# A change to a kernel

A Trainium2 kernel in Tile. Each change is traced through the code before it is run; then its result is given, and at the end why.

## The inputs

From the reference program:

~~~python
D_MODEL = 1024
BATCH = 1
SEQ = 1024
DEPTH = 1
DSA_PATTERNS = ((128, 1), (512, 4), (2048, 16))
DSA_GROUPS = 3
DSA_HEADS = 8
DSA_HEAD_DIM = 64
DSA_WIDTH = DSA_HEADS * DSA_HEAD_DIM
DSA_BLOCK = 128
ROPE_THETA = 10000.0
GDN_HEADS = 8
GDN_KEY_DIM = 64
GDN_VAL_DIM = 64
GDN_K_WIDTH = GDN_HEADS * GDN_KEY_DIM
GDN_V_WIDTH = GDN_HEADS * GDN_VAL_DIM
GDN_CONV = 4
GDN_CHUNK = 64
NORM_EPS = 1e-6
IN_SIZES = (
    DSA_GROUPS * 3 * DSA_WIDTH,
    DSA_WIDTH,
    2 * GDN_K_WIDTH + GDN_V_WIDTH,
    GDN_V_WIDTH,
    GDN_HEADS,
    GDN_HEADS,
    D_MODEL,
    D_MODEL,
)
IN_WIDTH = sum(IN_SIZES)
kernel_name = 'hybrid_dilated_attn_gated_deltanet_block'
_drawn_inputs = setup_inputs
def setup_inputs(seed: int = 0) -> dict:
    key = jax.random.key(seed)
    ks = jax.random.split(key, 12)
    f32 = jnp.float32
    x = jax.random.normal(ks[0], (BATCH, SEQ, D_MODEL), f32)
    norm_w = 1.0 + 0.05 * jax.random.normal(ks[1], (DEPTH, D_MODEL), f32)
    w_in = jax.random.normal(ks[2], (DEPTH, D_MODEL, IN_WIDTH), f32) * D_MODEL ** -0.5
    conv_w = jax.random.normal(ks[3], (DEPTH, GDN_CONV, 2 * GDN_K_WIDTH + GDN_V_WIDTH), f32) * GDN_CONV ** -0.5
    a_log = jnp.log(jax.random.uniform(ks[4], (DEPTH, GDN_HEADS), f32, 1.0, 16.0))
    dt_bias = 0.5 * jax.random.normal(ks[5], (DEPTH, GDN_HEADS), f32)
    gdn_norm_w = 1.0 + 0.05 * jax.random.normal(ks[6], (DEPTH, GDN_VAL_DIM), f32)
    w_up_a = jax.random.normal(ks[7], (DEPTH, DSA_WIDTH, D_MODEL), f32) * DSA_WIDTH ** -0.5
    w_up_b = jax.random.normal(ks[8], (DEPTH, GDN_V_WIDTH, D_MODEL), f32) * GDN_V_WIDTH ** -0.5
    w_out = jax.random.normal(ks[9], (DEPTH, D_MODEL, D_MODEL), f32) * D_MODEL ** -0.5
    final_norm_w = 1.0 + 0.05 * jax.random.normal(ks[10], (D_MODEL,), f32)
    return {'x': x, 'norm_w': norm_w, 'w_in': w_in, 'conv_w': conv_w, 'a_log': a_log,
            'dt_bias': dt_bias, 'gdn_norm_w': gdn_norm_w, 'w_up_a': w_up_a, 'w_up_b': w_up_b,
            'w_out': w_out, 'final_norm_w': final_norm_w}
def setup_inputs(seed=0):
    import zlib
    import numpy as np
    out = dict(_drawn_inputs(seed))
    spreads = {}
    factors = {'gdn_norm_w': 3.654}
    for name, (base, spread) in spreads.items():
        noise = np.random.default_rng([zlib.crc32(name.encode()), seed]).standard_normal(out[name].shape)
        drawn = base * np.exp(spread * noise) if base else spread * noise
        out[name] = jnp.asarray(drawn.astype(out[name].dtype))
    for name, factor in factors.items():
        out[name] = (out[name] * factor).astype(out[name].dtype)
    return out
~~~

## The kernel

This version passes the check below. Parts that the changes do not touch are left out, as marked.

~~~python
from contextlib import ExitStack
import numpy as np
import concourse.bass as bass
import concourse.tile as tile
from concourse import mybir
from concourse._compat import with_exitstack
F32 = mybir.dt.float32
F16 = mybir.dt.float16
BF16 = mybir.dt.bfloat16
AF = mybir.ActivationFunctionType
ALU = mybir.AluOpType
AX = mybir.AxisListType
PSUM = bass.MemoryType.PSUM
S = 1024
D = 1024
KT = 8
EPS = 1e-6
H_SCALE = 16.0
W_SCALE = 256.0
P_SCALE = 1.0 / (H_SCALE * W_SCALE)
NEG = -1.0e30
U_ATT = 0
U_GDN = 18
U_Z = 24
U_GATE = 28
N_UNITS = 36
RUNS = 32
SOLVE_LATER = 1500
ATT_LEAD = 6
ATT_PACE = (2, 2, 1)
ATT_PACE_LAST = (2, 1, 1)
V_LAG = 14
K_LAG = 4
PACE = (3, 2, 3)
def att_unit(g, hs, what):
    return U_ATT + (g * 2 + hs) * 3 + what
def gdn_unit(hb, what):
    return U_GDN + hb * 3 + what
@with_exitstack
def hybrid_block(ctx: ExitStack, tc: tile.TileContext, A, dbg=None):
    nc = tc.nc
    V, SC, PE, GP = nc.vector, nc.scalar, nc.tensor, nc.gpsimd
    def dump(name, ap):
        if dbg and name in dbg:
            nc.sync.dma_start(out=dbg[name], in_=ap)
    def STT(out, in0, scalar, in1, op0, op1, eng=None):
        (eng or V).scalar_tensor_tensor(out, in0, scalar, in1, op0=op0, op1=op1)
    def TT(out, in0, in1, op, eng=None):
        (eng or V).tensor_tensor(out, in0, in1, op)
    ctx.enter_context(tc.manual_schedule(engines={nc.tensor.engine}))
    base = ctx.enter_context(tc.tile_pool(name="base", bufs=1))
    ps = ctx.enter_context(tc.tile_pool(name="ps", bufs=1, space=PSUM))
    def bank(tag, bufs):
        return ps.tile([128, 512], F32, name=f"ps_{tag}", tag=tag, bufs=bufs)
    start = [ctx.enter_context(ExitStack()) for _ in range(2)]
    wst = ctx.enter_context(tc.tile_pool(name="wst", bufs=1))
    sp = start[0].enter_context(tc.tile_pool(name="start", bufs=1))
    spr = start[1].enter_context(tc.tile_pool(name="startr", bufs=1, side="right"))
    xs = [(sp if i < 2 else spr).tile([128, KT, 256], F32, name=f"xs{i}") for i in range(4)]
    def load_x(i):
        for c in range(2):
            nc.sync.dma_start(out=xs[i][:, 4 * c:4 * c + 4], in_=A["xT"][i, :, 4 * c:4 * c + 4])
    load_x(0)
    cons = base.tile([128, A["cons"].shape[1]], F32, name="cons")
    nc.sync.dma_start(out=cons, in_=A["cons"])
    off = [0]
    def part(n):
        off[0] += n
        return cons[:, off[0] - n:off[0]]
    ident = part(128)
    later = part(128)
    upto = part(128)
    ones = part(128)
    half_ind = part(2)
# ... lines 75 to 81 left out
    hide_b = base.tile([128, 64], BF16, name="hide_b")
    ident_b = base.tile([128, 128], BF16, name="ident_b")
    cw = base.tile([128, 12, 4], F32, name="cw")
# ... lines 85 to 87 left out
    epsc = base.tile([128, 1], F32, name="epsc")
    V.memset(epsc, EPS)
    onec = base.tile([128, 1], F32, name="onec")
    V.memset(onec, 1.0)
    h_hi = base.tile([128, KT, S], F16, name="h_hi", tag="h_hi")
    h_lo = base.tile([128, KT, S], F16, name="h_lo", tag="h_lo")
    nw16 = base.tile([128, KT], F32, name="nw16")
    V.tensor_scalar(nw16, normw, H_SCALE, None, op0=ALU.mult)
    first = base.tile([128, 1], F32, name="first")
    SC.activation(first, epsc, AF.Sqrt)
    def load_w(src, c, n=256, eng=None):
        st = wst.tile([128, 4, n], F32, name="wstage", tag="wstage", bufs=2)
        (eng or nc.gpsimd).dma_start(out=st, in_=src[:, 4 * c:4 * c + 4])
        return st
    def w_hi(st, hi, c):
        SC.activation(hi[:, 4 * c:4 * c + 4], st, AF.Copy, scale=W_SCALE)
    def w_lo(st, hi, lo, c):
        STT(lo[:, 4 * c:4 * c + 4], st, W_SCALE, hi[:, 4 * c:4 * c + 4], ALU.mult, ALU.subtract)
    def split_w(src, hi, lo):
        for c in range(2):
            with tc.high_priority():
                st = load_w(src, c, hi.shape[2])
                w_hi(st, hi, c)
                w_lo(st, hi, lo, c)
    def unit_tiles():
        return [wst.tile([128, KT, 256], F16, name=n, tag=n, bufs=2) for n in ("whi", "wlo")]
    def load_unit(src):
        with tc.high_priority():
            hi, lo = unit_tiles()
        split_w(src, hi, lo)
        return hi, lo
    def mm3_steps(out, w, mov, ks=range(KT), first=True, last=True):
        wh, wl = w
        mh, ml = mov
        ks = list(ks)
        for i, k in enumerate(ks):
            PE.matmul(out, lhsT=wh(k), rhs=mh(k), start=first and i == 0, stop=False, skip_group_check=True)
            PE.matmul(out, lhsT=wh(k), rhs=ml(k), start=False, stop=False, skip_group_check=True)
            PE.matmul(out, lhsT=wl(k), rhs=mh(k), start=False, stop=last and i == len(ks) - 1,
                      skip_group_check=True)
            yield
    def mm3(*a, **kw):
        for _ in mm3_steps(*a, **kw):
            pass
    def proj(w, ct, hf, out):
        hi, lo = w
        p = bank("mm", 3)
        cs, ts = slice(ct * 128, ct * 128 + 128), slice(hf * 512, hf * 512 + 512)
        n = 0
        for _ in mm3_steps(p, (lambda k: hi[:, k, cs], lambda k: lo[:, k, cs]),
                           (lambda k: h_hi[:, k, ts], lambda k: h_lo[:, k, ts])):
            n += 1
            if n == KT:
                out(p)
            yield
    class Feed:
        def __init__(self):
            self.units, self.done, self.cur, self.late, self.now = [], set(), None, [], 0
        def add(self, name, src, gen):
            self.units.append((name, src, gen))
        def later(self, n, fn):
            self.late.append((self.now + n, fn))
        def step(self):
            if self.cur is None:
                if len(self.done) == len(self.units):
                    return False
                _, src, gen = self.units[len(self.done)]
                self.cur, self.left = gen(load_unit(src)), RUNS
            next(self.cur)
            self.left -= 1
            if self.left == 0:
                assert next(self.cur, "end") == "end"
                self.done.add(self.units[len(self.done)][0])
                self.cur = None
            self.now += 1
            due = [fn for n, fn in self.late if n <= self.now]
            self.late = [x for x in self.late if x[0] > self.now]
            for fn in due:
                fn()
            return True
        def tick(self, n, limit=None):
            for _ in range(n):
                if limit in self.done or not self.step():
                    break
        def until(self, name):
            while name not in self.done:
                assert self.step()
        def run(self, main, limit=None):
            for n in main:
                self.tick(n, limit)
    feed = Feed()
    rr = base.tile([128, 8], F32, name="rr")
    diag = base.tile([128, 2, 128], F32, name="diag", tag="diag", bufs=1)
    def add_squares(i, acc, c):
        eng = V if i == 0 else GP
        for k in (4 * c, 4 * c + 2):
            dst = acc if k == 0 else sp.tile([128, 2, 256], F32, name="sq", tag="sq", bufs=2)
            SC.activation(dst, xs[i][:, k:k + 2], AF.Square)
            if k:
                TT(acc, acc, dst, ALU.add, eng)
        if c:
            TT(acc[:, 0], acc[:, 0], acc[:, 1], ALU.add, eng)
    def new_acc():
        return sp.tile([128, 2, 256], F32, name="acc", tag="acc", bufs=1)
    def rstd(i, acc):
        pr = bank("G", 2)
        for tt in range(2):
            PE.matmul(pr[:, tt:tt + 1], lhsT=acc[:, 0, tt * 128:tt * 128 + 128], rhs=ones[:, 0:1],
                      start=(tt == 0), stop=True, skip_group_check=True)
        r = rr[:, 2 * i:2 * i + 2]
        SC.activation(r, pr[:, 0:2], AF.Sqrt, bias=epsc, scale=1.0 / D)
        V.reciprocal(r, r)
        TT(diag, ident[:, None, :].to_broadcast([128, 2, 128]), r[:, :, None].to_broadcast([128, 2, 128]), ALU.mult)
    def spread(i):
        pb = bank("G", 2)
        PE.matmul(pb[:, :256], lhsT=ones, rhs=diag.rearrange("p a b -> p (a b)"), start=True, stop=True)
        return pb
    def scale_x(i, pb, c, eng=None):
        for k in range(4 * c, 4 * c + 4):
            x = xs[i][:, k]
            STT(x, x, nw16[:, k:k + 1], pb[:, :256], ALU.mult, ALU.mult, eng)
    def split_h(i, c, n=4):
        for k in range(4 * c, 4 * c + 4, n):
            x, hl = xs[i][:, k:k + n], [h[:, k:k + n, i * 256:i * 256 + 256] for h in (h_hi, h_lo)]
            SC.copy(hl[0], x)
            TT(hl[1], x, hl[0], ALU.subtract)
    def quarter(p, w, ct, i):
        cs, ts = slice(ct * 128, ct * 128 + 128), slice(i * 256, i * 256 + 256)
        mm3(p[:, i % 2 * 256:i % 2 * 256 + 256], (lambda k: w[0][:, k, cs], lambda k: w[1][:, k, cs]),
            (lambda k: h_hi[:, k, ts], lambda k: h_lo[:, k, ts]), first=(i % 2 == 0))
    src = [A["w"][att_unit(2, 0, i)] for i in range(2)]
# ... lines 219 to 251 left out
        for ct in range(2):
# ... lines 253 to 274 left out
    o4 = ctx.enter_context(tc.tile_pool(name="o4", bufs=1))
    oT = {}
    def new_oT(br, ct, pool):
        oT[br, ct] = pool.tile([128, S], F32, name=f"oT{br}{ct}", tag=f"oT{br}", bufs=5)
    dram = {}
# ... lines 280 to 282 left out
    kp_ = ctx.enter_context(ExitStack())
    kp = kp_.enter_context(tc.tile_pool(name="keys", bufs=1, side="right"))
    kT = [kp.tile([128, 16, 64], F32, name=f"kT{c}") for c in range(4)]
    att = ctx.enter_context(ExitStack())
    ap = att.enter_context(tc.tile_pool(name="att", bufs=1, side="right"))
    ropex = ctx.enter_context(ExitStack())
    ropex.enter_context(tc.tile_pool(name="gap", bufs=1)).tile([128, 512], F32, name="gap")
    rp = ropex.enter_context(tc.tile_pool(name="rope", bufs=1))
    tabs = rp.tile([128, 2, S], F32, name="tabs")
    nc.sync.dma_start(out=tabs, in_=A["tabs"])
    amask = ap.tile([128, 384], F32, name="amask")
    nc.sync.dma_start(out=amask, in_=A["amask"])
    DIL = (1, 4, 8)
    def rope_evict(p, ct, offset=None):
        with tc.high_priority(offset=offset):
            x = rp.tile([128, 512], F32, name="rx", tag=f"rx{ct}", bufs=2)
            SC.copy(x, p)
        return x
    def rope_half(g, pt, hf, ab, offset=0):
        d = DIL[g]
        ts = slice(hf * 512, hf * 512 + 512)
        with tc.high_priority(offset=offset):
            cos, sin = tabs[:, 0, ts], tabs[:, 1, ts]
            for n, (u, v, op) in (("A", (0, 1, ALU.subtract)), ("B", (1, 0, ALU.add))):
                t1 = rp.tile([128, 512], F32, name="rt1", tag="rt1", bufs=1)
                t2 = rp.tile([128, 512], F32, name="rt2", tag="rt2", bufs=1)
                TT(t1, ab[u], cos, ALU.mult)
                TT(t2, ab[v], sin, ALU.mult)
                o = rp.tile([128, 512], F32, name="ro", tag="ro", bufs=2)
# ... lines 312 to 318 left out
    def rope_out(pt, pieces):
        with tc.high_priority():
            for name, dst in pieces:
                for hd in range(4):
                    for o in dst(hd):
                        nc.sync.dma_start(out=o, in_=pt[name][32 * hd:32 * hd + 32])
    def rope_tiles():
        return {n: rp.tile([128, S], F16, name=f"pc{n}", tag=f"pc{n}", bufs=1) for n in ("Ah", "Al", "Bh", "Bl")}
    def rope_unit(g, tiles, what):
        def gen(w):
            pt = rope_tiles()
            pieces = pieces_of(tiles(), what)
            for hf in range(2):
                ab = []
                def out(p):
                    ab.append(rope_evict(p, len(ab)))
                    if len(ab) == 2:
                        rope_half(g, pt, hf, ab)
                        if hf == 1:
                            rope_out(pt, pieces)
                for ct in range(2):
                    yield from proj(w, ct, hf, out)
        return gen
    def rope_first(g, ws, pieces):
        pts = [rope_tiles(), {}]
        for n in "AB":
            both = ap.tile([128, 2, S], F16, name=f"pk{n}", tag="Vh" if n == "A" else "Vl", bufs=2)
# ... lines 346 to 348 left out
        ab = [q, [bank("S", 2), bank("S", 2)]]
# ... lines 350 to 356 left out
    def qk_tiles():
        return (ap.tile([128, 4, S], F16, name="Qs", tag="Qs", bufs=2),
                ap.tile([128, 4, S], F16, name="Ks", tag="Ks", bufs=2),
                ap.tile([128, 2, S], F16, name="Kl", tag="Kl", bufs=2))
    def pieces_of(tiles, what):
        Q, K, Kl = tiles[:3]
        def qrow(base_even, base_odd):
            return lambda hd: [Q[b:b + 32, hd] for b in [base_even if hd % 2 == 0 else base_odd]]
        if what == 0:
            return [("Ah", qrow(0, 64)), ("Bh", qrow(32, 96)), ("Al", qrow(64, 0)), ("Bl", qrow(96, 32))]
        return [
            ("Ah", lambda hd: [K[0:32, hd], K[64:96, hd]]),
            ("Bh", lambda hd: [K[32:64, hd], K[96:128, hd]]),
            ("Al", lambda hd: [Kl[64 * (hd % 2):64 * (hd % 2) + 32, hd // 2]]),
            ("Bl", lambda hd: [Kl[64 * (hd % 2) + 32:64 * (hd % 2) + 64, hd // 2]]),
        ]
    def tok(g, h, k, j):
        if g == 0:
            return h[:, k, j * 128:j * 128 + 128]
        if g == 1:
            return h[:, k].rearrange("p (n r) -> p r n", r=4)[:, j // 2, 128 * (j % 2):128 * (j % 2) + 128]
        return h[:, k].rearrange("p (n r) -> p r n", r=8)[:, j]
    def v_unit(g, tiles):
        def gen(w):
            wh, wl = w
            Vh = ap.tile([128, 8, 256], F16, name="Vh", tag="Vh", bufs=2)
            Vl = ap.tile([128, 8, 256], F16, name="Vl", tag="Vl", bufs=2)
            tiles().extend([Vh, Vl])
            for jj in range(4):
                p = bank("mm", 3)
                for u in range(2):
                    j = 2 * jj + u
                    for i, _ in enumerate(mm3_steps(
                            p[:, u * 256:u * 256 + 256], (lambda k: tok(g, h_hi, k, j), lambda k: tok(g, h_lo, k, j)),
                            (lambda k: wh[:, k], lambda k: wl[:, k]), first=(u == 0))):
                        if u == 1 and i == KT - 1:
                            with tc.high_priority():
                                vh = Vh[:, 2 * jj:2 * jj + 2].rearrange("p a b -> p (a b)")
                                vl = Vl[:, 2 * jj:2 * jj + 2].rearrange("p a b -> p (a b)")
                                SC.activation(vh, p, AF.Copy, scale=H_SCALE * P_SCALE)
                                STT(vl, p, H_SCALE * P_SCALE, vh, ALU.mult, ALU.subtract)
                        if i % 2:
                            yield
        return gen
    cexp = 0.125 / (H_SCALE * H_SCALE)
    def att_run(g, hs, ts, pace):
# ... lines 403 to 405 left out
        def blocks(j):
            if g == 2:
                return [j]
            first = j == 0 if g == 0 else j % 2 == 0
            return [j] if first else [j - 1, j]
        def scores(s):
# ... lines 412 to 415 left out
            if par == 0:
                osbs[j] = ap.tile([128, 264], F32, name="osb", tag="osb", bufs=3)
# ... lines 418 to 429 left out
            P = ap.tile([128, 2, 256], F32, name="sm", tag="sm", bufs=2)
# ... lines 431 to 439 left out
        def turn(s):
            nk = len(blocks(steps[s][0]))
            P = Ps.pop(s)
# ... lines 443 to 448 left out
            th = ap.tile([128, 512], F16, name="th", tag="th", bufs=2)
            tl = ap.tile([128, 512], F16, name="tl", tag="tl", bufs=2)
# ... lines 451 to 497 left out
    def combine(hs, j, osb):
        rows = slice(j * 128, j * 128 + 128)
        og = ap.tile([128, 2, 264], F32, name="og", tag="og", bufs=2)
        for i, g in enumerate((1, 2)):
            nc.sync.dma_start(out=og[:, i], in_=dram[g, hs][rows])
        md = ap.tile([128, 3, 8], F32, name="md", tag="md", bufs=2)
        V.tensor_copy(md[:, 0], osb[:, 256:264])
        V.tensor_copy(md[:, 1:3], og[:, :, 256:264])
        sml = ap.tile([128, 3, 4], F32, name="sml", tag="sml", bufs=2)
        f = ap.tile([128, 3, 4], F32, name="f", tag="f", bufs=2)
        mx = ap.tile([128, 3, 4], F32, name="mx", tag="mx", bufs=2)
# ... lines 509 to 511 left out
        SC.activation(f, sml, AF.Exp, scale=-1.0)
# ... lines 513 to 517 left out
        def hv(x):
            return x.rearrange("p (h v) -> p h v", v=64)
        for i, src in ((1, og[:, 0, :256]), (2, og[:, 1, :256]), (0, osb[:, :256])):
            TT(hv(src), hv(src), f[:, i, :, None].to_broadcast([128, 4, 64]), ALU.mult)
        acc = ap.tile([128, 256], F32, name="acc", tag="acc", bufs=2)
        TT(acc, og[:, 0, :256], og[:, 1, :256], ALU.add)
        TT(acc, acc, osb[:, :256], ALU.add)
        def turn_out():
            pt = bank("G", 2)
            for c in range(2):
                PE.transpose(pt[:, c * 128:c * 128 + 128], acc[:, c * 128:c * 128 + 128], ident)
            for c in range(2):
                SC.copy(oT["a", 2 * hs + c][:, rows], pt[:, c * 128:c * 128 + 128])
        return turn_out
    wba = wst.tile([128, 4, 256], F32, name="wba", tag="wstage", bufs=2)[:, 0, :128].rearrange("p (k c) -> p k c", c=16)
    nc.gpsimd.dma_start(out=wba, in_=A["w_ba"])
    wbas = base.tile([128, KT, 32], F16, name="wbas", tag="diag", bufs=1)
    SC.activation(wbas[:, :, 0:16], wba, AF.Copy, scale=W_SCALE)
    STT(wbas[:, :, 16:32], wba, W_SCALE, wbas[:, :, 0:16], ALU.mult, ALU.subtract)
    sig = {}
    gsp = {}
    gpool = [rp, "ro"]
    def gate_unit(i, out):
        br, u = ("a", i) if i < 4 else ("b", i - 4)
        def gen(w):
            for c in range(2):
                for hf in range(2):
                    def take(p):
                        with tc.high_priority():
                            out(br, 2 * u + c, hf, p)
                    yield from proj(w, c, hf, take)
        feed.add(("gate", i), A["w"][U_GATE + i], gen)
    def gate_spill(br, dt, hf, p):
        if hf == 0:
            gsp[br, dt] = tc.dram_tile([128, S], F32, name=f"gsp{br}{dt}")
        t = gpool[0].tile([128, 512], F32, name="gst", tag=gpool[1], bufs=2)
        SC.activation(t, p, AF.Tanh, scale=0.5 * P_SCALE)
        nc.sync.dma_start(out=gsp[br, dt][:, hf * 512:hf * 512 + 512], in_=t)
    def gate_keep(pool, tag, bufs):
        def f(br, dt, hf, p):
            if hf == 0:
                sig[br, dt] = pool().tile([128, S], F32, name=f"sg{br}{dt}", tag=tag, bufs=bufs)
            SC.activation(sig[br, dt][:, hf * 512:hf * 512 + 512], p, AF.Tanh, scale=0.5 * P_SCALE)
        return f
    sets = [(g, hs) for g in (2, 1, 0) for hs in range(2)]
    tiles = {}
    def tiles_of(s):
        def get():
            if s not in tiles:
                tiles[s] = list(qk_tiles())
            return tiles[s]
        return get
    for s in sets:
        src = [A["w"][att_unit(*s, i)] for i in range(3)]
# ... lines 572 to 591 left out
    pp_ = pctx.enter_context(tc.tile_pool(name="gpre", bufs=1))
    gpool[:] = pp_, "gst"
    def conv_unit(hb, what, dst_of, then=None):
        def gen(w):
            for c in range(2):
                cidx = 4 * what + 2 * hb + c
                dst = dst_of(c)
                last = []
                for hf in range(2):
                    def take(p):
                        with tc.high_priority():
                            xc = pp_.tile([128, 515], F32, name="xc", tag="xc", bufs=2)
                            if hf == 0:
                                V.memset(xc[:, 0:3], 0.0)
                            else:
                                V.tensor_copy(xc[:, 0:3], last[0][:, 512:515])
                            SC.copy(xc[:, 3:515], p)
                            a = pp_.tile([128, 512], F32, name="ca", tag="ca", bufs=2)
                            SC.activation(a, p, AF.Copy, scale=cw[:, cidx, 3:4])
                            for j in (2, 1, 0):
                                STT(a, xc[:, j:j + 512], cw[:, cidx, j:j + 1], a, ALU.mult, ALU.add)
                            th = pp_.tile([128, 512], F32, name="cth", tag="cth", bufs=1)
                            SC.activation(th, a, AF.Tanh)
                            STT(dst[:, 8 * hf:8 * hf + 8].rearrange("p c i -> p (c i)"), th, 1.0, a,
                                ALU.add, ALU.mult)
                        last.append(xc)
                        if hf == 1 and then:
                            then(c, dst)
                    yield from proj(w, c, hf, take)
# ... lines 621 to 623 left out
    for hb in range(2):
        conv_unit(hb, 1, lambda c, hb=hb: kT[2 * hb + c])
    ba = pp_.tile([128, 8, 16], F32, name="ba")
# ... lines 627 to 638 left out
    beta = kp.tile([128, 8, 8], F32, name="beta")
    gg = kp.tile([128, 8, 8], F32, name="gg")
    tmpa = pp_.tile([128, 8, 8], F32, name="tmpa")
    SC.activation(beta, ba[:, :, 0:8], AF.Exp, scale=-1.0)
    V.tensor_scalar(beta, beta, 1.0, None, op0=ALU.add)
# ... lines 644 to 646 left out
    SC.activation(tmpa, tmpa, AF.Exp, scale=-1.0)
    SC.activation(tmpa, tmpa, AF.Ln, bias=onec)
    STT(gg, gg, 0.0, tmpa, ALU.max, ALU.add)
    ea = pp_.tile([128, 8], F32, name="ea")
    SC.activation(ea, alog, AF.Exp)
    STT(gg, gg, -1.0, ea[:, None, :].to_broadcast([128, 8, 8]), ALU.mult, ALU.mult)
    eG = kp.tile([128, 8, 8], F32, name="eG")
    eGl = kp.tile([128, 8, 8], F32, name="eGl")
    dec = kp.tile([128, 8, 2, 4], F32, name="dec")
# ... lines 656 to 660 left out
    gx = pp_.tile([128, 8, 2, 8], F32, name="gx")
    for c2 in range(2):
        V.tensor_scalar(gx[:, :, c2], gg, half_ind[:, c2:c2 + 1], None, op0=ALU.mult)
    ones64 = pp_.tile([128, 64], F32, name="ones64")
# ... lines 665 to 676 left out
    for ct in range(4):
        dump(f"oTa{ct}", oT["a", ct])
    att.close()
    gctx = ctx.enter_context(ExitStack())
    gp = gctx.enter_context(tc.tile_pool(name="gdn", bufs=1, side="right"))
    p2_ = pctx.enter_context(tc.tile_pool(name="gpre2", bufs=1))
    def bc(x, n):
        return x[..., None].to_broadcast(list(x.shape) + [n])
    qT = [gp.tile([128, 16, 64], F32, name=f"qT{c}") for c in range(4)]
    E = [gp.tile([128, 8, 2, 2, 64], F32, name=f"E{hb}") for hb in range(2)]
    MT = [gp.tile([128, 8, 2, 2, 64], F32, name=f"MT{hb}") for hb in range(2)]
    Rv = gp.tile([128, 8, 8, 64], F32, name="Rv")
    kss = gp.tile([128, 8, 8], F32, name="kss")
    qss = gp.tile([128, 8, 8], F32, name="qss")
    rk = gp.tile([128, 8, 8], F32, name="rk")
    rq = gp.tile([128, 8, 8], F32, name="rq")
    brk = gp.tile([128, 8, 8], F32, name="brk")
    bgk = gp.tile([128, 8, 8], F32, name="bgk")
    def rnorm(dst, ssum, post):
        tt = p2_.tile([128, 8, 4], F32, name="rn", tag="rn", bufs=2)
        SC.activation(tt, ssum, AF.Sqrt, bias=epsc)
        V.reciprocal(dst, tt)
        if post != 1.0:
            V.tensor_scalar(dst, dst, post, None, op0=ALU.mult)
    def heads_h2(x):
        return x.rearrange("p t (q e) -> p t e q", e=2)
    def decay(hb):
        gh = heads_h2(gg[:, :, 4 * hb:4 * hb + 4])
        for t in range(8):
            gm = p2_.tile([128, 2, 2, 64], F32, name="gm", tag="gm", bufs=2)
            TT(gm, bc(gh[:, t], 64), upto64[:, None, None, :].to_broadcast([128, 2, 2, 64]), ALU.mult)
            p = bank("G", 2)
            PE.matmul(p[:, :256], lhsT=later, rhs=gm.rearrange("p a b c -> p (a b c)"), start=True, stop=False)
            PE.matmul(p[:, :256], lhsT=ident_b, rhs=hide_b[:, None, :].to_broadcast([128, 4, 64]),
                      start=False, stop=True)
            SC.activation(E[hb][:, t].rearrange("p a b c -> p (a b c)"), p[:, :256], AF.Exp)
            feed.tick(2)
    def sumsq(hb, src, dst):
        for t in range(8):
            p = bank("G", 2)
            for c in range(2):
                PE.transpose(p[:, c * 128:c * 128 + 128],
                             src[2 * hb + c][:, 2 * t:2 * t + 2].rearrange("p c i -> p (c i)"), ident)
            sq = p[:, :256].rearrange("p (h c) -> p h c", c=64)
            SC.activation(sq, sq, AF.Square)
            V.tensor_reduce(dst[:, t, 4 * hb:4 * hb + 4], sq, AX.X, ALU.add)
            feed.tick(1)
    def pairs(hb, src, dst):
        for t0 in (0, 4):
            for h2 in range(2):
                p = bank("G", 2)
                rows = slice(64 * h2, 64 * h2 + 64)
                for tt in range(4):
                    for c in range(2):
                        for c2 in range(2):
                            ch = 2 * (t0 + tt) + c2
                            o = (tt * 2 + c) * 64
                            PE.matmul(p[64 * c2:64 * c2 + 64, o:o + 64], lhsT=kT[2 * hb + c][rows, ch],
                                      rhs=src[2 * hb + c][rows, ch], start=(tt == 0 and c == 0), stop=True,
                                      skip_group_check=True)
                fl = lambda x: x[:, t0:t0 + 4, h2].rearrange("p t q i -> p t (q i)")
                TT(fl(dst), p.rearrange("p (t m) -> p t m", t=4), fl(E[hb]), ALU.mult)
                feed.tick(2)
    def keys_side(hb):
        hsl = slice(4 * hb, 4 * hb + 4)
        sumsq(hb, kT, kss)
        rnorm(rk[:, :, hsl], kss[:, :, hsl], 1.0)
        TT(brk[:, :, hsl], rk[:, :, hsl], beta[:, :, hsl], ALU.mult)
        TT(bgk[:, :, hsl], brk[:, :, hsl], eG[:, :, hsl], ALU.mult)
        pack = p2_.tile([128, 2, 8, 4], F32, name="pack", tag="pack", bufs=1)
        for i, x in enumerate((brk, rk)):
            V.tensor_copy(pack[:, i].rearrange("p t (e q) -> p t e q", e=2), heads_h2(x[:, :, hsl]))
        pairs(hb, kT, MT[hb])
        m_d = tc.dram_tile([4, 32, 32, 32], F32, name=f"m_d{hb}")
        for kb in range(4):
            b = kb % 2
            nc.sync.dma_start(out=m_d[kb].rearrange("n j i -> j n i"),
                              in_=MT[hb][32 * kb:32 * kb + 32].rearrange("p t e q i -> p (t e q) i")[:, :, 32 * b:32 * b + 32])
        feed.tick(4)
        pp = bank("G", 2)
        PE.transpose(pp[0:64, 0:128], pack.rearrange("p a t h -> p (a t h)"), ident)
        packT = p2_.tile([64, 128], F32, name="packT", tag="packT", bufs=1)
        SC.copy(packT, pp[0:64, 0:128])
        sc_d = tc.dram_tile([2, 4, 32, 32], F32, name=f"sc_d{hb}")
        for i in range(2):
            nc.sync.dma_start(out=sc_d[i].rearrange("k n i -> n k i"),
                              in_=packT[32 * i:32 * i + 32].rearrange("p (k i) -> p k i", i=32))
        bsc = p2_.tile([128, 2, 32], F32, name="bsc", tag="bsc", bufs=2)
        nc.sync.dma_start(out=bsc, in_=sc_d.rearrange("a k n i -> (k n) a i"))
        return m_d, bsc
    def solve(hb, m_d, bsc):
        As = p2_.tile([128, 32, 32], F32, name="As", tag="As", bufs=1)
# ... lines 769 to 771 left out
        X = p2_.tile([128, 32, 32], F32, name="X", tag="X", bufs=1)
        GP.memset(X, 0.0)
        GP.memset(X.rearrange("p a b -> p (a b)")[:, ::33], 1.0)
        for k in range(31):
            n = 31 - k
            tmp = p2_.tile([128, 256], F32, name="stmp", tag="stmp", bufs=1)
# ... lines 778 to 781 left out
        T1 = p2_.tile([128, 32, 32], F32, name="T1", tag="As", bufs=1)
# ... lines 783 to 789 left out
    def merge(hb, u_d, t_d):
        U = MT[hb]
        T1p = p2_.tile([128, 8, 4, 32], F32, name="T1p", tag="T1p", bufs=1)
# ... lines 793 to 799 left out
        def left(t):
# ... lines 801 to 807 left out
            Y = p2_.tile([128, 4, 32], F32, name="Y", tag="Y", bufs=2)
# ... lines 809 to 814 left out
        def right(t, Y):
            pu = bank("O", 1)
            for h in range(4):
                for c2 in range(2):
                    r = 64 * c2
                    PE.matmul(pu[r:r + 32, h * 32:h * 32 + 32], lhsT=Y[r + 32:r + 64, h],
                              rhs=U[r + 32:r + 64, t, h // 2, h % 2, 32:64],
                              start=(h == 0), stop=True, skip_group_check=True)
            for c2 in range(2):
                r = slice(64 * c2, 64 * c2 + 32)
                SC.copy(U[r, t, :, :, 32:64], pu[r, :128].rearrange("p (e q i) -> p e q i", e=2, q=2))
        Y = None
        for t in range(9):
# ... lines 828 to 832 left out
            Y = nY
    def values(hb):
        def then(c, vT):
            h0 = 4 * hb + 2 * c
            def turn(t0):
                p = bank("O", 1)
                for tt in range(4):
                    PE.transpose(p[:, tt * 128:tt * 128 + 128],
                                 vT[:, 2 * (t0 + tt):2 * (t0 + tt) + 2].rearrange("p c i -> p (c i)"), ident)
                TT(Rv[:, t0:t0 + 4, h0:h0 + 2], p.rearrange("p (t h v) -> p t h v", t=4, v=64),
                   bc(beta[:, t0:t0 + 4, h0:h0 + 2], 64), ALU.mult)
            feed.later(V_LAG, lambda: turn(0))
            feed.later(V_LAG + 3, lambda: turn(4))
        conv_unit(hb, 2, lambda c: p2_.tile([128, 16, 64], F32, name="vT", tag="vT", bufs=2), then)
    for hb in range(2):
        values(hb)
        gate_unit(3 + hb, gate_spill)
    for hb in range(2):
        conv_unit(hb, 0, lambda c, hb=hb: qT[2 * hb + c])
    gate_unit(5, gate_spill)
    side, solved = [], []
    for hb in range(2):
        decay(hb)
    for hb in range(2):
# ... lines 857 to 859 left out
        with tc.high_priority(offset=-SOLVE_LATER):
# ... lines 861 to 863 left out
    for hb in range(2):
        feed.until(("gdn", hb, 0))
        if hb:
            merge(1, *solved[1])
        else:
            feed.tick(K_LAG)
        pairs(hb, qT, E[hb])
        sumsq(hb, qT, qss)
        rnorm(rq[:, :, 4 * hb:4 * hb + 4], qss[:, :, 4 * hb:4 * hb + 4], 0.125)
    feed.until(("gate", 5))
    assert not feed.late
    at, U = E, MT
    pctx.close()
    cctx = ctx.enter_context(ExitStack())
    cp = cctx.enter_context(tc.tile_pool(name="chain", bufs=1, side="right"))
    fp = ctx.enter_context(tc.tile_pool(name="fin", bufs=1))
    fpb = ctx.enter_context(tc.tile_pool(name="finb", bufs=1))
    osp = {}
    zs = {}
    def z_unit(br, u, take):
        def gen(w):
            for c in range(2):
                for hf in range(2):
                    def out(p):
                        take(br, 2 * u + c, hf, p)
                    yield from proj(w, c, hf, out)
        feed.add(("z", br, u), A["w"][U_Z + 2 * (br == "b") + u], gen)
    def z_silu(out, p):
        with tc.high_priority():
            th = fp.tile([128, 512], F32, name="zt", tag="zt", bufs=1)
            SC.activation(th, p, AF.Tanh, scale=0.5 * P_SCALE)
            STT(out, th, 1.0, p, ALU.add, ALU.mult)
    def z_now(br, ct, hf, p):
        ts = slice(hf * 512, hf * 512 + 512)
        gate = fp.tile([128, 512], F32, name="zs", tag="zs", bufs=2)
        z_silu(gate, p)
        STT(gate, gate, 0.5 * P_SCALE * H_SCALE, oT[br, ct][:, ts], ALU.mult, ALU.mult)
        if hf == 0:
            osp[br, ct] = o4.tile([128, 2, S], F16, name=f"os{br}{ct}", tag=f"oT{br}", bufs=5)
        n = osp[br, ct]
        SC.copy(n[:, 0, ts], gate)
        TT(n[:, 1, ts], gate, n[:, 0, ts], ALU.subtract)
    def z_keep(br, ct, hf, p):
        if hf == 0:
            zs[ct] = fpb.tile([128, S], F32, name=f"zb{ct}", tag="oTb", bufs=5)
        z_silu(zs[ct][:, hf * 512:hf * 512 + 512], p)
# ... lines 910 to 913 left out
    Sb = cp.tile([128, 4, 128], F32, name="Sb")
    V.memset(Sb, 0.0)
    oss = gp.tile([128, 8, 8], F32, name="oss")
    ob = Rv
    def pv(x):
        return x.rearrange("p (h v) -> p h v", v=64)
    for t in range(8):
# ... lines 921 to 924 left out
        kdec = cp.tile([128, 8, 64], F32, name="kdec", tag="kdec", bufs=1)
        TT(kdec, pv(pkt), bc(eGl[:, t], 64), ALU.mult)
        oq = cp.tile([128, 8, 64], F32, name="oq", tag="oq", bufs=1)
        vn = cp.tile([128, 8, 64], F32, name="vn", tag="vn", bufs=2)
        for c2 in range(2):
# ... lines 930 to 939 left out
            z = cp.tile([128, 8, 64], F32, name="z", tag="z", bufs=1)
# ... lines 941 to 969 left out
        sq = cp.tile([128, 8, 64], F32, name="gsq2", tag="gsq2", bufs=1)
        SC.activation(sq, ob[:, t], AF.Square)
        V.tensor_reduce(oss[:, t], sq, AX.X, ALU.add)
    fac = gp.tile([128, 8, 8], F32, name="fac")
    TT(fac, rq, rq, ALU.mult)
    STT(fac, fac, 1.0 / 64.0, oss, ALU.mult, ALU.mult)
    SC.activation(fac, fac, AF.Sqrt, bias=epsc)
    V.reciprocal(fac, fac)
    TT(fac, fac, rq, ALU.mult)
    dram["ob"] = tc.dram_tile([S, 512], F32, name="ob_d")
    for t in range(8):
        TT(ob[:, t], ob[:, t], bc(fac[:, t], 64), ALU.mult)
        nc.sync.dma_start(out=dram["ob"][t * 128:t * 128 + 128], in_=ob[:, t].rearrange("p h v -> p (h v)"))
    feed.until(("z", "b", 1))
    cctx.close()
    gctx.close()
    kp_.close()
    fp2 = ctx.enter_context(tc.tile_pool(name="fin2", bufs=1))
    NR = 9
    for i in (6, 7):
        gate_unit(i, gate_keep(lambda: fp2, "sgk", 4))
    ots = []
    def load_ob(hf):
        for t in range(4 * hf, 4 * hf + 4):
            ot = fp2.tile([128, 512], F32, name="ot", tag="ot", bufs=4)
            nc.sync.dma_start(out=ot, in_=dram["ob"][t * 128:t * 128 + 128])
            ots.append(ot)
    load_ob(0)
    feed.until(("gate", 6))
    for hf in range(2):
        if hf:
            load_ob(1)
            for br, dt in sorted(gsp, key=lambda x: x[::-1]):
                sig[br, dt] = fp2.tile([128, S], F32, name=f"sg{br}{dt}", tag="sg2", bufs=NR)
                nc.sync.dma_start(out=sig[br, dt], in_=gsp[br, dt])
        for ct in range(4):
            ts = slice(hf * 512, hf * 512 + 512)
            p = bank("G", 2)
            for t in range(4):
                PE.transpose(p[:, t * 128:t * 128 + 128], ots[4 * hf + t][:, ct * 128:ct * 128 + 128], ident)
            STT(zs[ct][:, ts], p, gnw, zs[ct][:, ts], ALU.mult, ALU.mult)
            n = osp["b", ct] if ("b", ct) in osp else fpb.tile([128, 2, S], F16, name=f"osb{ct}", tag="oTb", bufs=5)
            osp["b", ct] = n
            sc = 0.5 * P_SCALE * H_SCALE
            SC.activation(n[:, 0, ts], zs[ct][:, ts], AF.Copy, scale=sc)
            STT(n[:, 1, ts], zs[ct][:, ts], sc, n[:, 0, ts], ALU.mult, ALU.subtract)
            feed.tick(3)
    feed.until(("gate", 7))
    m_hi = base.tile([128, KT, S], F16, name="m_hi", tag="h_hi")
    m_lo = base.tile([128, KT, S], F16, name="m_lo", tag="h_lo")
    wo_hi = fp2.tile([128, KT, D], F16, name="wo_hi")
    wo_lo = fp2.tile([128, KT, D], F16, name="wo_lo")
    for u in range(4):
        wh, wl = load_unit(A["w_up"][u])
        if u == 2:
            for uu in range(4):
                cs = slice(uu * 256, uu * 256 + 256)
                split_w(A["w_out"][uu], wo_hi[:, :, cs], wo_lo[:, :, cs])
        for c in range(2):
            dt = 2 * u + c
            cs = slice(c * 128, c * 128 + 128)
            for hf in range(2):
                ts = slice(hf * 512, hf * 512 + 512)
                for bi, br in enumerate("ab"):
                    p = bank("S", 2) if bi == 0 else bank("mm", 3)
                    mm3(p, (lambda k: wh[:, k, cs], lambda k: wl[:, k, cs]),
                        (lambda k: osp[br, k - 4 * bi][:, 0, ts], lambda k: osp[br, k - 4 * bi][:, 1, ts]),
                        ks=range(4 * bi, 4 * bi + 4))
                    with tc.high_priority():
                        STT(sig[br, dt][:, ts], sig[br, dt][:, ts], 1.0, p, ALU.add, ALU.mult)
                with tc.high_priority():
                    m = sig["a", dt][:, ts]
                    TT(m, m, sig["b", dt][:, ts], ALU.add)
                    sc = 0.5 * P_SCALE * H_SCALE
                    SC.activation(m_hi[:, dt, ts], m, AF.Copy, scale=sc)
                    STT(m_lo[:, dt, ts], m, sc, m_hi[:, dt, ts], ALU.mult, ALU.subtract)
    fw = fp2.tile([128, D], F32, name="fw")
    nc.sync.dma_start(out=fw, in_=A["fnw"])
    for t in range(8):
        tk = slice(t * 128, t * 128 + 128)
        xr = fp2.tile([128, D], F32, name="xr", tag="sg2", bufs=NR)
        nc.sync.dma_start(out=xr, in_=A["x"][tk])
        ss = fp2.tile([128, 4], F32, name="ss", tag="ss", bufs=2)
        junk = fp2.tile([128, 512], F32, name="junk", tag="sg2", bufs=NR)
# ... lines 1054 to 1065 left out
def _constants():
# ... lines 1067 to 1082 left out
    sc = H_SCALE * P_SCALE
    tabs = np.stack([np.tile(np.cos(ang).T, (4, 1)), np.tile(np.sin(ang).T, (4, 1))], axis=1) * sc
# ... lines 1085 to 1092 left out
    units = []
# ... lines 1094 to 1102 left out
    for hb in range(2):
# ... lines 1104 to 1109 left out
def _layout(x, norm_w, w_in, conv_w, a_log, dt_bias, gdn_norm_w, w_up_a, w_up_b, w_out, final_norm_w):
# ... lines 1111 to 1114 left out
    cons = np.concatenate([
# ... lines 1116 to 1120 left out
        np.tile(np.asarray(gdn_norm_w)[0], 2).reshape(128, 1),
# ... lines 1122 to 1124 left out
    up = np.concatenate([np.asarray(w_up_a)[0], np.asarray(w_up_b)[0]], axis=0)
# ... lines 1126 to 1138 left out
def kernel(**inputs):
    import concourse.bacc as _bacc
    from concourse.bass_utils import run_bass_kernel_spmd as _run
    arrays = _layout(**inputs)
    nc = _bacc.Bacc("TRN2", target_bir_lowering=False, num_devices=1)
    aps = {n: nc.dram_tensor(f"in_{n}", a.shape, mybir.dt.from_np(a.dtype), kind="ExternalInput").ap()
           for n, a in arrays.items()}
    aps["out"] = nc.dram_tensor("out_0", (S, D), F32, kind="ExternalOutput").ap()
    with tile.TileContext(nc) as tc:
        hybrid_block(tc, aps)
    r = _run(nc, [{f"in_{n}": a for n, a in arrays.items()}], core_ids=[0])
    return r.results[0]["out_0"].reshape(1, S, D)
~~~

## The check

Each version is built for the chip and then run in the instruction-level simulator with its race detector on. The run must end, and the outputs must be finite and agree with the reference within bounds. A version can fail by a data race, a semaphore race, a deadlock, NaN or inf, wrong values, a read of memory that it has not written, or a refusal by the build. The simulator fills memory that was never written with NaN and refuses most reads of bytes that still belong to an earlier tile. Tile gives a tile its slot at its first write; tiles of one tag take their slots in the order in which the code first writes them, while other ready work may be reordered; a deadlock over slots is found when the kernel is built.

## Change 1, to the kernel above

~~~diff
--- before.py
+++ after.py
@@ -26,12 +26,14 @@
 N_UNITS = 36
 RUNS = 32
 SOLVE_LATER = 1500
+FETCH = (8, 14)
 ATT_LEAD = 6
 ATT_PACE = (2, 2, 1)
 ATT_PACE_LAST = (2, 1, 1)
 V_LAG = 14
 K_LAG = 4
 PACE = (3, 2, 3)
+OB_LAG = 12
 def att_unit(g, hs, what):
     return U_ATT + (g * 2 + hs) * 3 + what
 def gdn_unit(hb, what):
@@ -103,19 +105,8 @@
         SC.activation(hi[:, 4 * c:4 * c + 4], st, AF.Copy, scale=W_SCALE)
     def w_lo(st, hi, lo, c):
         STT(lo[:, 4 * c:4 * c + 4], st, W_SCALE, hi[:, 4 * c:4 * c + 4], ALU.mult, ALU.subtract)
-    def split_w(src, hi, lo):
-        for c in range(2):
-            with tc.high_priority():
-                st = load_w(src, c, hi.shape[2])
-                w_hi(st, hi, c)
-                w_lo(st, hi, lo, c)
     def unit_tiles():
         return [wst.tile([128, KT, 256], F16, name=n, tag=n, bufs=2) for n in ("whi", "wlo")]
-    def load_unit(src):
-        with tc.high_priority():
-            hi, lo = unit_tiles()
-        split_w(src, hi, lo)
-        return hi, lo
     def mm3_steps(out, w, mov, ks=range(KT), first=True, last=True):
         wh, wl = w
         mh, ml = mov
@@ -143,16 +134,35 @@
     class Feed:
         def __init__(self):
             self.units, self.done, self.cur, self.late, self.now = [], set(), None, [], 0
+            self.w, self.fetched = {}, []
         def add(self, name, src, gen):
             self.units.append((name, src, gen))
         def later(self, n, fn):
             self.late.append((self.now + n, fn))
+        def split(self, st, hi, lo, c):
+            w_hi(st, hi, c)
+            w_lo(st, hi, lo, c)
+        def fetch(self, src, tiles, at):
+            for c in range(2):
+                with tc.high_priority():
+                    st = load_w(src, c)
+                if at:
+                    self.later(at[c], lambda st=st, c=c: self.split(st, *tiles, c))
+                else:
+                    self.split(st, *tiles, c)
+        def prefetch(self, i):
+            if i < len(self.units) and i not in self.w:
+                self.w[i] = unit_tiles()
+                self.fetch(self.units[i][1], self.w[i], FETCH if i else None)
         def step(self):
             if self.cur is None:
                 if len(self.done) == len(self.units):
                     return False
-                _, src, gen = self.units[len(self.done)]
-                self.cur, self.left = gen(load_unit(src)), RUNS
+                i = len(self.done)
+                self.prefetch(i)
+                self.cur, self.left = self.units[i][2](self.w[i]), RUNS
+            if self.left == RUNS:
+                self.prefetch(len(self.done) + 1)
             next(self.cur)
             self.left -= 1
             if self.left == 0:
@@ -686,8 +696,6 @@
     E = [gp.tile([128, 8, 2, 2, 64], F32, name=f"E{hb}") for hb in range(2)]
     MT = [gp.tile([128, 8, 2, 2, 64], F32, name=f"MT{hb}") for hb in range(2)]
     Rv = gp.tile([128, 8, 8, 64], F32, name="Rv")
-    kss = gp.tile([128, 8, 8], F32, name="kss")
-    qss = gp.tile([128, 8, 8], F32, name="qss")
     rk = gp.tile([128, 8, 8], F32, name="rk")
     rq = gp.tile([128, 8, 8], F32, name="rq")
     brk = gp.tile([128, 8, 8], F32, name="brk")
@@ -711,16 +719,16 @@
                       start=False, stop=True)
             SC.activation(E[hb][:, t].rearrange("p a b c -> p (a b c)"), p[:, :256], AF.Exp)
             feed.tick(2)
-    def sumsq(hb, src, dst):
-        for t in range(8):
-            p = bank("G", 2)
-            for c in range(2):
-                PE.transpose(p[:, c * 128:c * 128 + 128],
-                             src[2 * hb + c][:, 2 * t:2 * t + 2].rearrange("p c i -> p (c i)"), ident)
-            sq = p[:, :256].rearrange("p (h c) -> p h c", c=64)
-            SC.activation(sq, sq, AF.Square)
-            V.tensor_reduce(dst[:, t, 4 * hb:4 * hb + 4], sq, AX.X, ALU.add)
-            feed.tick(1)
+    def sumsq(hb, src, space):
+        p = bank("G", 2)
+        for c in range(2):
+            sq = space(c)
+            SC.activation(sq, src[2 * hb + c].rearrange("p c i -> p (c i)"), AF.Square)
+            feed.tick(2)
+            for t in range(8):
+                PE.matmul(p[:, 4 * t + 2 * c:4 * t + 2 * c + 2], lhsT=sq[:, t * 128:t * 128 + 128], rhs=half_ind,
+                          start=(c == 0 and t == 0), stop=True, skip_group_check=True)
+        return p[:, :32].rearrange("p (t h) -> p t h", h=4)
     def pairs(hb, src, dst):
         for t0 in (0, 4):
             for h2 in range(2):
@@ -739,8 +747,8 @@
                 feed.tick(2)
     def keys_side(hb):
         hsl = slice(4 * hb, 4 * hb + 4)
-        sumsq(hb, kT, kss)
-        rnorm(rk[:, :, hsl], kss[:, :, hsl], 1.0)
+        kss = sumsq(hb, kT, lambda c: Rv[:, 4 * hb + 2 * c:4 * hb + 2 * c + 2].rearrange("p t h v -> p (t h v)"))
+        rnorm(rk[:, :, hsl], kss, 1.0)
         TT(brk[:, :, hsl], rk[:, :, hsl], beta[:, :, hsl], ALU.mult)
         TT(bgk[:, :, hsl], brk[:, :, hsl], eG[:, :, hsl], ALU.mult)
         pack = p2_.tile([128, 2, 8, 4], F32, name="pack", tag="pack", bufs=1)
@@ -868,8 +876,8 @@
         else:
             feed.tick(K_LAG)
         pairs(hb, qT, E[hb])
-        sumsq(hb, qT, qss)
-        rnorm(rq[:, :, 4 * hb:4 * hb + 4], qss[:, :, 4 * hb:4 * hb + 4], 0.125)
+        qss = sumsq(hb, qT, lambda c: p2_.tile([128, S], F32, name="qsq", tag="vT", bufs=2))
+        rnorm(rq[:, :, 4 * hb:4 * hb + 4], qss, 0.125)
     feed.until(("gate", 5))
     assert not feed.late
     at, U = E, MT
@@ -911,6 +919,8 @@
         z_unit("a", u, z_now)
     for u in range(2):
         z_unit("b", u, z_keep)
+    gpool[:] = fp, "gst"
+    gate_unit(6, gate_spill)
     Sb = cp.tile([128, 4, 128], F32, name="Sb")
     V.memset(Sb, 0.0)
     oss = gp.tile([128, 8, 8], F32, name="oss")
@@ -976,73 +986,68 @@
     SC.activation(fac, fac, AF.Sqrt, bias=epsc)
     V.reciprocal(fac, fac)
     TT(fac, fac, rq, ALU.mult)
-    dram["ob"] = tc.dram_tile([S, 512], F32, name="ob_d")
     for t in range(8):
         TT(ob[:, t], ob[:, t], bc(fac[:, t], 64), ALU.mult)
-        nc.sync.dma_start(out=dram["ob"][t * 128:t * 128 + 128], in_=ob[:, t].rearrange("p h v -> p (h v)"))
-    feed.until(("z", "b", 1))
-    cctx.close()
-    gctx.close()
-    kp_.close()
-    fp2 = ctx.enter_context(tc.tile_pool(name="fin2", bufs=1))
-    NR = 9
-    for i in (6, 7):
-        gate_unit(i, gate_keep(lambda: fp2, "sgk", 4))
-    ots = []
-    def load_ob(hf):
-        for t in range(4 * hf, 4 * hf + 4):
-            ot = fp2.tile([128, 512], F32, name="ot", tag="ot", bufs=4)
-            nc.sync.dma_start(out=ot, in_=dram["ob"][t * 128:t * 128 + 128])
-            ots.append(ot)
-    load_ob(0)
-    feed.until(("gate", 6))
+    feed.tick(OB_LAG)
     for hf in range(2):
-        if hf:
-            load_ob(1)
-            for br, dt in sorted(gsp, key=lambda x: x[::-1]):
-                sig[br, dt] = fp2.tile([128, S], F32, name=f"sg{br}{dt}", tag="sg2", bufs=NR)
-                nc.sync.dma_start(out=sig[br, dt], in_=gsp[br, dt])
         for ct in range(4):
             ts = slice(hf * 512, hf * 512 + 512)
             p = bank("G", 2)
             for t in range(4):
-                PE.transpose(p[:, t * 128:t * 128 + 128], ots[4 * hf + t][:, ct * 128:ct * 128 + 128], ident)
+                PE.transpose(p[:, t * 128:t * 128 + 128],
+                             ob[:, 4 * hf + t, 2 * ct:2 * ct + 2].rearrange("p h v -> p (h v)"), ident)
             STT(zs[ct][:, ts], p, gnw, zs[ct][:, ts], ALU.mult, ALU.mult)
             n = osp["b", ct] if ("b", ct) in osp else fpb.tile([128, 2, S], F16, name=f"osb{ct}", tag="oTb", bufs=5)
             osp["b", ct] = n
             sc = 0.5 * P_SCALE * H_SCALE
             SC.activation(n[:, 0, ts], zs[ct][:, ts], AF.Copy, scale=sc)
             STT(n[:, 1, ts], zs[ct][:, ts], sc, n[:, 0, ts], ALU.mult, ALU.subtract)
-            feed.tick(3)
-    feed.until(("gate", 7))
+            feed.tick(2)
+    feed.until(("gate", 6))
+    cctx.close()
+    gctx.close()
+    kp_.close()
+    fp2 = ctx.enter_context(tc.tile_pool(name="fin2", bufs=1))
+    NR = 10
+    gate_unit(7, gate_keep(lambda: fp2, "sgk", 2))
+    for br, dt in sorted(gsp, key=lambda x: x[::-1]):
+        sig[br, dt] = fp2.tile([128, S], F32, name=f"sg{br}{dt}", tag="sg2", bufs=NR)
+        nc.sync.dma_start(out=sig[br, dt], in_=gsp[br, dt])
     m_hi = base.tile([128, KT, S], F16, name="m_hi", tag="h_hi")
     m_lo = base.tile([128, KT, S], F16, name="m_lo", tag="h_lo")
     wo_hi = fp2.tile([128, KT, D], F16, name="wo_hi")
     wo_lo = fp2.tile([128, KT, D], F16, name="wo_lo")
+    def up_unit(u):
+        def gen(w):
+            wh, wl = w
+            for c in range(2):
+                dt = 2 * u + c
+                cs = slice(c * 128, c * 128 + 128)
+                if u < 2:
+                    uu = 2 * u + c
+                    us = slice(uu * 256, uu * 256 + 256)
+                    feed.fetch(A["w_out"][uu], [wo_hi[:, :, us], wo_lo[:, :, us]], (10, 13))
+                for hf in range(2):
+                    ts = slice(hf * 512, hf * 512 + 512)
+                    for bi, br in enumerate("ab"):
+                        p = bank("S", 2) if bi == 0 else bank("mm", 3)
+                        for i, _ in enumerate(mm3_steps(
+                                p, (lambda k: wh[:, k, cs], lambda k: wl[:, k, cs]),
+                                (lambda k: osp[br, k - 4 * bi][:, 0, ts], lambda k: osp[br, k - 4 * bi][:, 1, ts]),
+                                ks=range(4 * bi, 4 * bi + 4))):
+                            if i == 3:
+                                STT(sig[br, dt][:, ts], sig[br, dt][:, ts], 1.0, p, ALU.add, ALU.mult)
+                            if i == 3 and bi:
+                                m = sig["a", dt][:, ts]
+                                TT(m, m, sig["b", dt][:, ts], ALU.add)
+                                sc = 0.5 * P_SCALE * H_SCALE
+                                SC.activation(m_hi[:, dt, ts], m, AF.Copy, scale=sc)
+                                STT(m_lo[:, dt, ts], m, sc, m_hi[:, dt, ts], ALU.mult, ALU.subtract)
+                            yield
+        feed.add(("up", u), A["w_up"][u], gen)
     for u in range(4):
-        wh, wl = load_unit(A["w_up"][u])
-        if u == 2:
-            for uu in range(4):
-                cs = slice(uu * 256, uu * 256 + 256)
-                split_w(A["w_out"][uu], wo_hi[:, :, cs], wo_lo[:, :, cs])
-        for c in range(2):
-            dt = 2 * u + c
-            cs = slice(c * 128, c * 128 + 128)
-            for hf in range(2):
-                ts = slice(hf * 512, hf * 512 + 512)
-                for bi, br in enumerate("ab"):
-                    p = bank("S", 2) if bi == 0 else bank("mm", 3)
-                    mm3(p, (lambda k: wh[:, k, cs], lambda k: wl[:, k, cs]),
-                        (lambda k: osp[br, k - 4 * bi][:, 0, ts], lambda k: osp[br, k - 4 * bi][:, 1, ts]),
-                        ks=range(4 * bi, 4 * bi + 4))
-                    with tc.high_priority():
-                        STT(sig[br, dt][:, ts], sig[br, dt][:, ts], 1.0, p, ALU.add, ALU.mult)
-                with tc.high_priority():
-                    m = sig["a", dt][:, ts]
-                    TT(m, m, sig["b", dt][:, ts], ALU.add)
-                    sc = 0.5 * P_SCALE * H_SCALE
-                    SC.activation(m_hi[:, dt, ts], m, AF.Copy, scale=sc)
-                    STT(m_lo[:, dt, ts], m, sc, m_hi[:, dt, ts], ALU.mult, ALU.subtract)
+        up_unit(u)
+    feed.until(("up", 3))
     fw = fp2.tile([128, D], F32, name="fw")
     nc.sync.dma_start(out=fw, in_=A["fnw"])
     for t in range(8):
~~~

### Trace

1. Inventory, in diff order.
 - Constants: `FETCH = (8, 14)` and `OB_LAG = 12` are added.
 - `split_w` and `load_unit` are removed.
 - `Feed` gains `w`, `split`, `fetch`, `prefetch`. It touches tags `whi`, `wlo`, `wstage` (2 slots each). The split is delayed through `later`.
 - `kss` and `qss` lose their SBUF tiles.
 - `sumsq` becomes a Square into SBUF scratch plus 16 two-column matmuls into one `G` bank. Scratch is `Rv` for keys and tag `vT` for queries.
 - `gate_unit(6, gate_spill)` is queued behind the z units, with `gst` tiles in `fp`.
 - The DRAM tile for `ob` goes; the transposes read `ob` directly.
 - Gate 7 is added after `feed.until(("gate", 6))`; tag `sgk` has 2 slots and `sg2` has `NR = 10`.
 - The up-projection becomes four feed units, and `w_out` is fetched inside units 0 and 1.

2. `sumsq` shapes. The Square reads `kT` as [128, 1024]. The scratch `Rv[:, 4*hb+2*c : ...+2]` is 2·8·64 = 1024 values, so the sizes agree. Each matmul has `lhsT` [128, 128] and `rhs=half_ind` [128, 2], and gives 128 tokens by 2 heads. Columns are `4*t+2*c`: t=0,c=0 gives 0..1; t=3,c=1 gives 14..15; t=7,c=1 gives 30..31. All are disjoint.

3. Does the single `start` in that bank lose sums? Only `c == 0 and t == 0` starts. The Trainium skill's PSUM page says that this clears the bits of the whole 2 KiB bank on the written quadrants, and that a later matmul without it overwrites where the bit is clear. The other 15 matmuls write new columns, so each overwrites once. ScalarE then reads `p[:, :32]` as [128, 8, 4] into `tt` of the same shape. The two `feed.tick(2)` calls run projections in bank `mm` and turns in bank `O`, not `G`. This closes.

4. Does the key scratch overwrite live `Rv` values? `turn(t0)` writes `Rv[:, t0:t0+4, h0:h0+2]`, and nothing writes these values again before the chain reads them. If the feed is empty when `values(0)` is added, the two `decay` calls tick 2·8·2 = 32 steps. The output for c=0, hf=1 comes in step 16, where `now` is 15, so `turn(0)` is due at 29 and `turn(4)` at 32. `keys_side(0)` would then write squares over `Rv[:, 0:4]`. With a backlog of earlier units the turns move later and the scratch comes first. The backlog and the calls around `keys_side` are in left-out lines (665 to 676, 857 to 863), so this stays an open risk and carries no part of the verdict.

5. Query scratch: `p2_` tag `vT`, [128, S] F32, is the same 4 KiB as a `vT` tile. `feed.until(("gdn", hb, 0))` comes after both value units in the queue, with a gate unit between the second one and the first query unit. The last value turn, at V_LAG + 3 = 17 steps, has therefore run. This closes.

6. `Feed`, steady case. At the first step of unit i, `self.left == RUNS` holds, so `self.prefetch(len(self.done) + 1)` issues the loads of unit i+1 and queues its splits at `now+8` and `now+14`. Unit i lasts 32 steps. Both halves of `whi`/`wlo` are written 18 or more steps before unit i+1 reads them. Two slots hold units i and i+1. The steady case holds.

7. `Feed`, first unit. For i = 0, `FETCH if i else None` gives None, and `fetch` calls `self.split` at once, before `next(self.cur)`. This holds.

8. What of a unit i > 0 that was not yet in `units` when unit i−1 took its first step? `if i < len(self.units) and i not in self.w` makes that prefetch do nothing, and it is tried only while `left == RUNS`. The unit is then fetched by `self.prefetch(i)` in the `self.cur is None` branch, with `at = FETCH` because i is nonzero. The splits go into `late`, and the same `step` goes on to `next(self.cur)`.

9. Does that case occur? `feed.until(("gate", 5))` runs while gate 5 is the last unit added; `assert not feed.late` follows, and only later comes `z_unit("a", u, z_now)`. At gate 5's first step, i+1 equals `len(self.units)`, so nothing is prefetched. The first z unit has an index far above 0 and meets step 8.

10. Run of that z unit, with `now` = N at its first step. `unit_tiles()` returns new `whi`, `wlo` tiles. Two `load_w` DMAs fill `wstage`. The splits are due at N+8 and N+14. Then `proj(w, 0, 0, out)` emits its first group: `PE.matmul(out, lhsT=wh(k), rhs=mh(k), ...)` with k=0, which reads `hi[:, 0, 0:128]`. Step 2 reads k=1, step 4 reads k=3, step 5 reads k=4, step 8 reads k=7. `self.now += 1` and the `due` loop come after `next`, so `split` for c=0 (k 0..3) is emitted only at the end of step 8, and c=1 (k 4..7) at the end of step 14. All 24 matmuls of the first bank read before any writer exists in program order.

11. Can Tile's ordering save it? Dependencies follow the order in which accesses are written in the code. The read comes first, so the later `w_hi` write is ordered after the matmul rather than before it. PE is also under `manual_schedule`. `high_priority` in `fetch` covers only `load_w` and moves no write ahead of an earlier-traced read. The new `whi` tile has no first write yet, hence no contents of its own: what is read is unwritten, or belongs to the earlier unit in that slot.

12. The same happens again at gate 7: `gate_unit(7, ...)` is added after `feed.until(("gate", 6))`, so gate 6's first step found no successor. Its weights are also split 8 and 14 steps late.

13. Tail. An up unit yields 2·2·2·4 = 32 times, equal to `RUNS`. `i == 3` is the last of four k steps, after `stop`. Gates 0 to 6 spill 14 tiles, and `sg2` has 10 slots; they are loaded in dt order and consumed in dt order, so an eleventh load waits for the release of an early one. In up units 0 and 1, four `wstage` tiles are queued for two slots. The D load may wait for B's split at +14 while D's split is emitted at +13; only PE is manually scheduled, so ScalarE and VectorE work may be reordered past it. No cycle shows.

14. `ob` transposes: they read `ob[:, 4*hf+t, 2*ct:2*ct+2]`, 128 columns after the `fac` multiply. `cctx`, `gctx` and `kp_` close only after `feed.until(("gate", 6))`. This closes.

15. Weighing. Steps 8 to 11 give a fault that is certain on every schedule: the first z unit multiplies with weight tiles that no instruction has written yet. Gate 7 repeats it later. The `Rv` overlap of step 4 is only possible and would be a matter of values. The forecast is a read of tile memory before it is written; a builder refusal of that same read is the nearest alternative.

Verdict before the run: it reads memory that it has not written, or goes out of bounds (chance of passing: 4 in 100).

### Result

The version read memory that it had not written, or went out of bounds.

~~~text
RuntimeError: Attempt to read data for sbuf tensor whi_6483 (id: 727) accessed memory that's potentially conflicting with
  - whi_5288 (line 109, id: 589)
~~~

## Trying a fix

Steps 8 to 11 found this fault: matmuls read a new `whi` tile before its delayed split. The message's reader is `whi_6483` (id 727); the bytes still belong to `whi_5288` (id 589), and line 109 is its allocation in `unit_tiles`. Which late-added unit read it is not shown.

~~~diff
--- before.py
+++ after.py
@@ -151,8 +151,8 @@
                 else:
                     self.split(st, *tiles, c)
-        def prefetch(self, i):
+        def prefetch(self, i, at):
             if i < len(self.units) and i not in self.w:
                 self.w[i] = unit_tiles()
-                self.fetch(self.units[i][1], self.w[i], FETCH if i else None)
+                self.fetch(self.units[i][1], self.w[i], at)
         def step(self):
             if self.cur is None:
@@ -160,8 +160,8 @@
                     return False
                 i = len(self.done)
-                self.prefetch(i)
+                self.prefetch(i, None)
                 self.cur, self.left = self.units[i][2](self.w[i]), RUNS
             if self.left == RUNS:
-                self.prefetch(len(self.done) + 1)
+                self.prefetch(len(self.done) + 1, FETCH)
             next(self.cur)
             self.left -= 1
~~~

Every unit fetched at its own start is now split before `next(self.cur)`, gate 7 and the first z unit included; prefetched units keep the delays. No tile is added and the immediate loads and splits alternate in `wstage` order. The main risk is the `Rv` scratch of `keys_side`, which may overwrite finished value turns and which the first fault could have hidden; the left-out calls decide it. The crossed w_out splits weigh less. Chance of passing: 72 in 100.

The patched version passed the check.

The check passed, so every `whi` and `wlo` read it executed had its write first; the patched version was not run on a chip. The run does not show which unit had failed. This is a cure: a unit not fetched before it becomes current is split before `next(self.cur)`. It gives up the delayed split for such units only. Queueing the late units before their predecessor's first step would be another place to mend.

## Why change 1 failed

The rule is in the code: the write of a unit's weights must be emitted before the first matmul that reads them. Before the change `gen(load_unit(src))` kept it, since `load_unit` emitted both splits before the generator took a step, whenever the unit had been added. A chip would be harmed too: by the code, the matmuls would use bytes left in the slot instead of this unit's weights.

The trace in hindsight. Steps 8 to 11 decided it and hold: 8 steps of 3 matmuls, 24 in all, precede the first split. Which unit the message met stays open. Step 9 supposes that the left-out lines add no unit after gate 5, and a unit earlier than the first z unit may also have been added late. Step 12's second place, gate 7, is mended by the same lines. Step 4's `Rv` doubt rested on left-out lines; its printed lines are unchanged in the patched version, so the check did not object there. Step 13's order, a split at +13 whose load may wait for one at +14, also remains and passed.

To carry over. When weight preparation is delayed behind a work queue, check the first unit added after its predecessor took its first step: the prefetch found no successor, so each part of its conversion must still be emitted before the first matmul that reads that part.
